# A change to a kernel

A Trainium2 kernel in raw Bass. Each change is traced through the code before it is run; then its result is given, and at the end why.

## The inputs

From the reference program:

~~~python
D_MODEL = 1024
BATCH = 1
SEQ = 2048
DEPTH = 1
DEC_BATCH = 8
DEC_SEQ = 4
PAST_LEN = 4096
PAGE_SIZE = 128
HEAD_DIM = 64
A_HEADS = 4
A_KV_HEADS = 2
A_WINDOW = 128
B_HEADS = 6
B_PATTERNS = ((128, 1), (512, 4), (2048, 16))
B_WINDOW_MAX = 2048
C_HEADS = 6
DECAY_LORA = 64
AAA_LORA = 64
GATE_LORA = 128
D_FF = 4 * D_MODEL
Q_BLOCK = 128
RMS_EPS = 1e-5
GN_EPS = 64e-5
A_Q = A_HEADS * HEAD_DIM
A_KV = A_KV_HEADS * HEAD_DIM
B_W = B_HEADS * HEAD_DIM
C_W = C_HEADS * HEAD_DIM
C_PROJ = 3 * C_W + DECAY_LORA + AAA_LORA + GATE_LORA
IN_COLS = A_Q + 2 * A_KV + 3 * B_W + C_PROJ
MIX_W = A_Q + B_W + C_W
IN_SPLITS = (A_Q, A_Q + A_KV, A_Q + 2 * A_KV, A_Q + 2 * A_KV + B_W,
             A_Q + 2 * A_KV + 2 * B_W, A_Q + 2 * A_KV + 3 * B_W)
C_SPLITS = (C_W, 2 * C_W, 3 * C_W, 3 * C_W + DECAY_LORA, 3 * C_W + DECAY_LORA + AAA_LORA)
kernel_name = 'hybrid_swa_sink_dilated_rwkv7_step'
~~~

The reference program's inputs, by name, type and shape:

~~~text
x_prompt: float32 [1, 2048, 1024]
x_sample: float32 [8, 4, 1024]
cache_a_k: float32 [1, 8, 128, 2, 64]
cache_a_v: float32 [1, 8, 128, 2, 64]
cache_b_k: float32 [1, 8, 2048, 6, 64]
cache_b_v: float32 [1, 8, 2048, 6, 64]
state_c_wkv: float32 [1, 8, 6, 64, 64]
state_c_shift: float32 [1, 8, 1408]
norm1_g: float32 [1, 1024]
norm2_g: float32 [1, 1024]
w_in: float32 [1, 1024, 3072]
w_out: float32 [1, 1024, 1024]
a_sink: float32 [1, 4]
c_mu: float32 [1, 1408]
c_w0: float32 [1, 384]
c_w2: float32 [1, 64, 384]
c_a0: float32 [1, 384]
c_a2: float32 [1, 64, 384]
c_g2: float32 [1, 128, 384]
c_k_k: float32 [1, 384]
c_k_a: float32 [1, 384]
c_r_k: float32 [1, 6, 64]
c_ln_w: float32 [1, 384]
c_ln_b: float32 [1, 384]
mlp_up: float32 [1, 1024, 4096]
mlp_down: float32 [1, 4096, 1024]
final_norm_g: float32 [1024]
~~~

## The kernel

This version passes the check below. Parts that the changes do not touch are left out, as marked.

~~~python
from contextlib import ExitStack
import numpy as np
import concourse.bass as bass
from concourse import mybir
F32 = mybir.dt.float32
F32R = mybir.dt.float32r
ACT = mybir.ActivationFunctionType
ALU = mybir.AluOpType
AX = mybir.AxisListType
P = 128
D = 1024
KC = D // P
SEQ, NB, NQ = 2048, 8, 4
NS = NB * NQ
T = SEQ + NS
TG = 416
NG = T // TG
HD = 64
FMB = 20
ZC0 = 9
NV = 512
EPS = 1e-5
class Scope:
    def __init__(self, nc, ctx, outer):
        self.nc, self.ctx, self.outer = nc, ctx, outer
    def sb(self, name, shape, dt=F32):
        return self.ctx.enter_context(self.nc.sbuf_tensor(name, shape, dt))
# ... lines 28 to 34 stand in the diff
        xh = s.sb("p1_xh", [P, KC, T], F32R)
        xl = s.sb("p1_xl", [P, KC, T], F32R)
        rs = s.sb("p1_rs", [P, TG])
        g = s.sb("p1_g", [P, KC])
        on = s.sb("p1_ones", [P, P])
        eps = s.sb("p1_eps", [P, 1])
        wr = s.sb("p1_wr", [P, KC, P])
# ... lines 42 to 44 left out
        with ExitStack() as start:
# ... lines 46 to 49 left out
        bank = [s.ps(f"p1_bank{i}", [P, 512]) for i in range(NG)]
        sbank = s.ps("p1_sum", [P, 512])
        vbank = [s.ps(f"p1_vbank{i}", [P, NV]) for i in range(2)]
        x_in = [s.sem(f"p1_x_in{i}") for i in range(2)]
        consts_in = s.sem("p1_consts_in")
# ... lines 55 to 70 left out
        tiles = [(P * i, P) for i in range(SEQ // P)] + [(SEQ, NS)]
# ... lines 72 to 74 left out
        cols = lambda gi: slice(gi * TG, (gi + 1) * TG)
# ... lines 76 to 78 left out
        block = ctx.enter_context(nc.Block())
        @block.sync
        def _(sp):
            def load_x(gi):
                if gi >= 2:
                    sp.wait_ge(h_low, gi - 1)
                sp.dma_start(xs[gi % 2][:, :, :], xT[:, :, cols(gi)]).then_inc(x_in[gi % 2], 16)
            load_x(0)
            sp.dma_start(on[:, :], ones).then_inc(consts_in, 16)
            sp.dma_start(g[:, :], g1).then_inc(consts_in, 16)
# ... lines 89 to 96 left out
            for n, (b, gi) in enumerate(start_order):
                sp.wait_ge(evac, n + 1)
                sp.dma_start(projT[b, :, cols(gi)], ob[n % NG][:, 0:TG]).then_inc(stored[n % NG], 16)
            sp.wait_ge(w_low, 3)
            sp.dma_start(wr[:, :, :], w_fm[3]).then_inc(w_in, 16)
            with sp.Fori(1, FMB // 2 - 1) as i:
                for j in range(2):
                    for gi in range(NG):
                        sp.wait_ge(evac, (2 * i + j) * NG + gi + 1)
                        sp.dma_start(projT[2 * i + j, :, cols(gi)], ob[gi][:, 0:TG]).then_inc(stored[gi], 16)
# ... lines 107 to 168 left out
        def _(act):
# ... lines 170 to 180 left out
            for gi in range(NG):
# ... lines 182 to 186 left out
                act.activation(rs[:, :], sbank[:, 0:TG], ACT.Sqrt, bias=eps[:, 0:1], scale=1.0 / D).then_inc(rooted, 1)
# ... lines 188 to 190 left out
                act.activation(xh[:, :, cols(gi)], xs[gi % 2][:, :, :], ACT.Copy).then_inc(h_high, 1)
                if gi == 0:
                    high_w(1, 1)
                for _ in (start_steps[gi - 1] if gi else []) + (start_steps[gi] if gi == NG - 1 else []):
# ... lines 195 to 197 left out
                    act.activation(ob[n % NG][:, 0:TG], bank[n % NG][:, 0:TG], ACT.Copy).then_inc(evac, 1)
# ... lines 199 to 201 left out
            def copy_block(i, j, more):
                for gi in range(NG):
                    act.wait_ge(stored[gi], (2 * i + j) * 16)
                    act.wait_ge(block_done, (2 * i + j) * NG + gi + 1)
                    act.activation(ob[gi][:, 0:TG], bank[gi][:, 0:TG], ACT.Copy).then_inc(evac, 1)
                    if gi == 0 and more:
                        high_w(2 * i + j + 1, 1 - j)
                    if gi < VP and not more:
                        act.wait_ge(w_in, (FMB + gi + 1) * 16)
                        act.activation(vpart(wvh, gi), wr[:, :, :].rearrange("p k n -> p (k n)"), ACT.Copy).then_inc(w_high, 1)
# ... lines 212 to 217 left out
        def _(dve):
# ... lines 219 to 223 left out
            dve.wait_ge(consts_in, 32)
            for gi in range(NG):
                dve.wait_ge(rooted, gi + 1)
                dve.reciprocal(rs[:, :], rs[:, :]).then_inc(norm_step, 1)
# ... lines 228 to 250 left out
            for t, (r0, n) in enumerate(tiles):
                dve.wait_ge(v_done, t + 1)
                dve.wait_ge(stored[t % NG], 16 * (FMB + t // NG))
                dve.tensor_copy(ob[t % NG][0:n, :], vbank[t % 2][0:n, :]).then_inc(v_evac, 1)
TQ = SEQ // P
SCALE = HD ** -0.5
A_PAIRS, B_PAIRS = 2, 3
PAIRS = A_PAIRS + B_PAIRS
# ... lines 259 to 343 stand in the diff
            for u in range(PAIRS):
                if u + 2 < PAIRS:
                    load(u + 2)
                sp.wait_ge(o_copied, TQ * (u + 1))
# ... lines 348 to 514 stand in the diff
A_WIN = 128
NKA = A_WIN + NQ + 1
def sample_attention(nc, outer, projT, vtok, kbT, vb, kaT, va, mask_b, mask_a, sink_a, ident, mixT):
    RB, RA = 6 * NQ, 4 * NQ
    NBUF = 3
    with ExitStack() as ctx:
        s = Scope(nc, ctx, outer)
# ... lines 522 to 528 left out
        kc = [s.sb(f"p3_kc{i}", [P, B_PAIRS, NKC]) for i in range(NBUF)]
        vc = [s.sb(f"p3_vc{i}", [P, NTB, 384]) for i in range(NBUF)]
# ... lines 531 to 535 left out
        idt = s.sb("p3_ident", [P, P])
        rw = [s.sb(f"p3_row{i}", [RB, NKB]) for i in range(2)]
        pr = [s.sb(f"p3_prob{i}", [RB, NKB]) for i in range(2)]
        mx = s.sb("p3_mx", [RB, NB, 4])
        st = s.sb("p3_st", [RB, NB, 4])
        pt = [s.sb(f"p3_pt{i}", [P, NTB + 1, RB]) for i in range(2)]
# ... lines 542 to 545 left out
        mo = s.sb("p3_mo", [P, PAIRS, NS])
        sbank = [s.ps(f"p3_s{i}", [P, 512]) for i in range(4)]
        tbank = s.ps("p3_t", [P, NTB + 1, RB])
        obank = s.ps("p3_o", [P, B_PAIRS, 8])
# ... lines 550 to 555 left out
        scored = s.sem("p3_scored")
        masked = s.sem("p3_masked")
        reduced = s.sem("p3_reduced")
        biased = s.sem("p3_biased")
        expd = s.sem("p3_expd")
        inverted = s.sem("p3_inverted")
        normed = s.sem("p3_normed")
        turned = s.sem("p3_turned")
        t_copied = s.sem("p3_t_copied")
        summed = s.sem("p3_summed")
        o_copied = s.sem("p3_o_copied")
# ... lines 567 to 573 left out
        block = ctx.enter_context(nc.Block())
# ... lines 575 to 582 left out
        def _(sp):
            for dst, src in consts:
                sp.dma_start(dst, src).then_inc(c_in, 16)
            for b in range(NB):
                if b == 2:
                    for dst, src in consts_a:
                        sp.dma_start(dst, src).then_inc(a_in, 16)
                if b >= NBUF:
                    sp.wait_ge(summed, b - NBUF + 1)
                sp.dma_start(kc[b % NBUF][:, :, :], kbT[b]).then_inc(cache_in[b % NBUF], 16)
                sp.dma_start(vc[b % NBUF][:, :, :], vb[b]).then_inc(cache_in[b % NBUF], 16)
            sp.wait_ge(o_copied, NB)
            sp.wait_ge(a_copied, 3)
            sp.dma_start(mixT[0:PAIRS, :, SEQ:T].rearrange("u p t -> p u t"), mo[:, :, :]).then_inc(stored, 16)
            sp.wait_ge(stored, 16)
        @block.tensor
        def _(pe):
# ... lines 600 to 654 left out
        def _(act):
            for b in range(NB):
                act.wait_ge(biased, b + 1)
                if b >= 2:
                    act.wait_ge(turned, b - 1)
                act.activation(pr[b % 2][:, :], rw[b % 2][:, :], ACT.Exp, bias=st[:, b, 1:2], scale=SCALE,
                               accum_out=st[:, b, 2:3]).then_inc(expd, 1)
                act.wait_ge(turned, b + 1)
                if b >= 2:
                    act.wait_ge(summed, b - 1)
                act.activation(pt[b % 2][:, 0:NTB, :], tbank[:, 0:NTB, :], ACT.Copy)
                act.activation(pt[b % 2][0:NQ, NTB, :], tbank[0:NQ, NTB, :], ACT.Copy).then_inc(t_copied, 1)
            act.wait_ge(a_step, 3)
            act.activation(ra[:, :, :], ra[:, :, :], ACT.Exp, scale=SCALE).then_inc(a_expd, 1)
# ... lines 669 to 683 left out
            def normalise(b):
                dve.wait_ge(expd, b + 1)
                dve.reciprocal(st[:, b, 3:4], st[:, b, 2:3]).then_inc(inverted, 1)
                dve.wait_ge(inverted, b + 1)
                dve.tensor_scalar(pr[b % 2][:, :], pr[b % 2][:, :], st[:, b, 3:4], None, ALU.mult).then_inc(normed, 1)
            def copy_out(b):
                dve.wait_ge(summed, b + 1)
                for h in range(2):
                    i = dve.tensor_copy(mo[half(h), A_PAIRS:PAIRS, NQ * b:NQ * (b + 1)],
                                        obank[half(h), :, NQ * h:NQ * (h + 1)])
                i.then_inc(o_copied, 1)
            def mask(b):
                dve.wait_ge(scored, b + 1)
                if b >= 2:
                    dve.wait_ge(expd, b - 1)
                for j, (c0, c1) in enumerate(((0, 512), (512, NKB))):
                    dve.tensor_tensor_reduce(rw[b % 2][:, c0:c1], sbank[2 * (b % 2) + j][0:RB, 0:c1 - c0], mb[:, c0:c1],
                                             1.0, -3.0e38, ALU.add, ALU.max, mx[:, b, j:j + 1]).then_inc(masked, 1)
                dve.wait_ge(masked, 2 * b + 2)
                dve.tensor_reduce(st[:, b, 0:1], mx[:, b, 0:2], AX.X, ALU.max).then_inc(reduced, 1)
                dve.wait_ge(reduced, b + 1)
                dve.tensor_scalar(st[:, b, 1:2], st[:, b, 0:1], -SCALE, None, ALU.mult).then_inc(biased, 1)
# ... lines 706 to 740 left out
    far = (i < 1536) & (i % 16 < NQ)
# ... lines 742 to 754 left out
    def __init__(self, sem):
        self.sem, self.number, self.count, self.rehearse = sem, {}, 0, True
# ... lines 757 to 769 left out
def rwkv(nc, outer, tag, sample, src, shift0, state0, cst, wts, mixT, col0, state_out):
    nb, nq = (NB, NQ) if sample else (1, 256)
    W = nb * nq
    C = NS if sample else 64
# ... lines 774 to 779 left out
    parts = [slice(0, C), slice(HD, HD + C)] if sample else [slice(0, P)]
# ... lines 781 to 805 left out
        w2 = s.sb(n_("w2"), [P, 384])
        g2 = s.sb(n_("g2"), [P, 384])
# ... lines 808 to 838 left out
        S = Steps(s.sem(n_("scalar_step")))
# ... lines 840 to 850 left out
        bank = lambda i, n, w: q[i][:, 0:n * w].rearrange("p (u w) -> p u w", u=n)
# ... lines 852 to 1244 left out
                V.done(e.tensor_tensor(S1[:, :, 0, :], S0[:, gc % 2, :, 0, :], bank(4, NP3, HD), ALU.add), ("sum", gc), seg)
# ... lines 1246 to 1349 left out
        for _, steps in walks:
            steps.rehearse, steps.count = False, 0
        block = ctx.enter_context(nc.Block())
# ... lines 1353 to 1376 left out
        def _(pe):
            pe.wait_ge(c_in, 16 * len(consts))
            pe.wait_ge(zeroed, 1)
            tensor_walk(pe)
        @block.scalar
        def _(act):
            act.wait_ge(c_in, 16 * len(consts))
            act.wait_ge(zeroed, 1)
            scalar_walk(act)
        @block.vector
        def _(dve):
            dve.wait_ge(c_in, 16 * len(consts))
            dve.memset(cc[:, 0:1], GN_EPS)
            if not sample:
                dve.memset(z[:, :, 0, 0:1], 0.0)
            dve.tensor_scalar(omka[:, :], par[:, KA:KA + 3], -1.0, 1.0, ALU.mult, ALU.add)
            for p in range(NP3):
                i = dve.tensor_scalar(rko[:, p, :], hones[:, :], pv(RK, p), None, ALU.mult)
            i.then_inc(zeroed, 1)
            dve.wait_ge(zeroed, 1)
            if sample:
                dve.memset(am[:, :, :, :].rearrange("p a b c -> p (a b c)"), 0.0).then_inc(zeroed, 1)
            else:
                dve.memset(S0[:, 0].rearrange("p a b v -> p (a b v)"), 0.0).then_inc(zeroed, 1)
            vector_walk(dve)
        @block.gpsimd
        def _(pool):
            pool.wait_ge(c_in, 16 * len(consts))
            pool_walk(pool)
# ... lines 1406 to 1417 left out
        out[tag + "I"] = tile(i == j, U)
# ... lines 1419 to 1427 left out
    tiles = [(P * i, P) for i in range(SEQ // P)] + [(SEQ, NS)]
# ... lines 1429 to 1435 left out
        idt = s.sb("p5_ident", [P, P])
# ... lines 1437 to 1447 left out
        consts_in = s.sem("p5_consts_in")
# ... lines 1449 to 1459 left out
        inverted = s.sem("p5_inverted")
        scaled = s.sem("p5_scaled")
        turned = s.sem("p5_turned")
# ... lines 1463 to 1465 left out
        block = ctx.enter_context(nc.Block())
# ... lines 1467 to 1502 left out
            def turn(t):
                if t == 0:
                    pe.wait_ge(consts_in, 32)
                n = tiles[t][1]
                pe.wait_ge(scaled, t + 1)
                if t:
                    pe.wait_ge(h_out, t)
                for k in range(KC):
                    tr = pe.transpose(tp[k // 4][:, k % 4, 0:n], xn[t % 2][0:n, k * P:(k + 1) * P], idt[0:n, 0:n])
                tr.then_inc(turned, 1)
# ... lines 1513 to 1572 left out
            def copy_out(t):
                n = tiles[t][1]
                dve.wait_ge(turned, t + 1)
                if t >= 2:
                    dve.wait_ge(h_stored[t % 2], 16 * (t // 2))
                for k in range(KC):
                    c = dve.tensor_scalar(ht[t % 2][:, k, 0:n], tp[k // 4][:, k % 4, 0:n], g[:, k:k + 1], None, ALU.mult)
                c.then_inc(h_out, 1)
# ... lines 1581 to 1596 left out
NSUP = FFB // SUP
# ... lines 1598 to 1605 left out
def mlp_half(nc, outer, tag, c0, groups, tiles, h2T, x2, w_up, w_dn, fg, y_out):
    W = sum(n for _, n in groups)
    ng, nt = len(groups), len(tiles)
    NU, ND = ng, (4 if 2 * nt % 4 == 0 else 3)
    with ExitStack() as ctx:
# ... lines 1611 to 1652 left out
        block = ctx.enter_context(nc.Block())
# ... lines 1654 to 1717 left out
        def _(act):
# ... lines 1719 to 1736 left out
            def body(sup, par=None):
                first = par is None and sup == 0
                last = par is None and sup == NSUP - 1
# ... lines 1740 to 1749 left out
                for j in range(SUP):
                    act.wait_ge(wd_in[j], (sup + 1) * 16)
                    act.activation(wdh[:, j], wdr[:, j], ACT.Copy).then_inc(wd_high, 1)
# ... lines 1753 to 1757 left out
            for a, (t0, n) in enumerate(tiles):
# ... lines 1759 to 1762 left out
                act.activation(for_junk, y[0:n, a, :], ACT.Square, accum_out=st[0:n, 0, a:a + 1]).then_inc(stat_step, 1)
                act.wait_ge(stat_step, 2 * a + 1)
                act.activation(st[0:n, 1, a:a + 1], st[0:n, 0, a:a + 1], ACT.Sqrt,
                               bias=eps[0:n, 0:1], scale=1.0 / D).then_inc(stat_step, 1)
        @block.vector
        def _(dve):
# ... lines 1769 to 1775 left out
            def low_u(sup, j, par, first):
                for g, (g0, n) in enumerate(groups):
# ... lines 1778 to 1782 left out
                    dve.tensor_tensor(sq[:, q, 0:n], r[:, q, 0:n], r[:, q, 0:n], ALU.mult).then_inc(u_sq, 1)
# ... lines 1784 to 1787 left out
            def normalise(a):
                n = tiles[a][1]
                dve.wait_ge(stat_step, 2 * a + 2)
                dve.reciprocal(st[0:n, 2, a:a + 1], st[0:n, 1, a:a + 1]).then_inc(norm_step, 1)
                dve.wait_ge(norm_step, 2 * a + 1)
                ys = y[0:n, a, :]
                dve.scalar_tensor_tensor(out=ys, in0=ys, scalar=st[0:n, 2, a:a + 1], in1=fgb[0:n, :],
                                         op0=ALU.mult, op1=ALU.mult).then_inc(norm_step, 1)
            def add_down(sup, first, last=False):
                if first:
                    dve.wait_ge(y_in, 16 * nt)
                for a, (t0, n) in enumerate(tiles):
                    for h in range(2):
# ... lines 1801 to 1805 left out
                        dve.tensor_tensor(ys, ys, db[b % ND][0:n, :], ALU.add).then_inc(y_added, 1)
                    if last and a >= 2:
                        normalise(a - 2)
            def body(sup, par=None):
                first = par is None and sup == 0
                last = par is None and sup == NSUP - 1
# ... lines 1812 to 1822 left out
            low_up(0, 0)
            for k in range(KC):
                low_h(k)
            dve.wait_ge(fg_in, 16)
            super_loop(dve, body)
            add_down(NSUP - 1, False, last=True)
# ... lines 1829 to 1845 stand in the diff
        out_project(nc, outer, mixT, A["x"], A["w_o"], A["g2"], A["cst_ident"], x2, h2T)
        tiles = [(P * i, P) for i in range(8)]
        mlp_half(nc, outer, "ma", 0, [(0, 512), (512, 512)], tiles, h2T, x2, A["w_up"], A["w_dn"], A["fg"], A["y"])
        mlp_half(nc, outer, "mb", SEQ // 2, [(0, 352), (352, 352), (704, 352)], tiles + [(SEQ // 2, NS)], h2T, x2,
                 A["w_up"], A["w_dn"], A["fg"], A["y"])
def kernel(**inputs):
    import concourse.bacc as bacc
    from concourse.bass_utils import run_bass_kernel_spmd as run
    I = {k: np.asarray(v) for k, v in inputs.items()}
    nc = bacc.Bacc("TRN2", target_bir_lowering=False, num_devices=1)
    arrays, A = {}, {}
    def give(name, a):
        a = np.ascontiguousarray(a)
        arrays[name] = a
        A[name] = nc.dram_tensor(name, a.shape, mybir.dt.from_np(a.dtype), kind="ExternalInput").ap()
    cols = lambda a, n: a.reshape(n, P).T
# ... lines 1862 to 1875 left out
    give("sink_a", np.broadcast_to(np.repeat(I["a_sink"][0], NQ)[:, None, None], (4 * NQ, NB, 1)))
    give("lora", np.concatenate([I["c_w2"][0], I["c_a2"][0]], 0))
    give("c_g2", I["c_g2"][0])
    give("cst_par", np.concatenate([cols(I["c_mu"][0], NZ)] + [cols(I[k][0].reshape(-1), NP3) for k in
                                   ("c_w0", "c_a0", "c_k_k", "c_k_a", "c_ln_w", "c_ln_b", "c_r_k")], 1))
    order = sample_order()
    kb = I["cache_b_k"][0][:, order[:NKC]].reshape(NB, NKC, B_PAIRS, P)
    give("kbT", kb.transpose(0, 3, 2, 1))
    give("vb", I["cache_b_v"][0][:, order[:NKC]].reshape(NB, NTB, P, 384).transpose(0, 2, 1, 3))
    give("kaT", I["cache_a_k"][0].reshape(NB, A_WIN, P).transpose(2, 0, 1))
# ... lines 1886 to 1895 stand in the diff
        A[name] = nc.dram_tensor("out_" + name, shape, F32, kind="ExternalOutput").ap()
    decoder_trunk(nc, A)
    r = run(nc, [arrays], core_ids=[0]).results[0]
    y, projT, vtok = r["out_y"], r["out_projT"], r["out_vtok"]
    def rows(blocks, lo, hi, *shape):
        return np.ascontiguousarray(projT[blocks][:, :, lo:hi].transpose(2, 0, 1)).reshape(*shape)
    def values(c0, c1, lo, hi, *shape):
        return np.ascontiguousarray(vtok[lo:hi, c0:c1]).reshape(*shape)
    def state(a, n):
        return np.ascontiguousarray(a.reshape(2, HD, NP3, n, HD).transpose(3, 2, 0, 4, 1)).reshape(1, n, 6, HD, HD)
# ... lines 1906 to 1914 left out
~~~

## The check

Each version is built for the chip and then run in the instruction-level simulator with its race detector on. The run must end, and the outputs must be finite and agree with the reference within bounds. A version can fail by a data race, a semaphore race, a deadlock, NaN or inf, wrong values, a read of memory that it has not written, or a refusal by the build. The simulator fills memory that was never written with NaN and refuses most reads of bytes that still belong to an earlier tile. The race detector takes semaphore waits and drains, with what follows from them, as order. Queue order serves between TensorE's matmuls and transposes, except in the row-tile case below; on another engine it does not order a compute instruction's write after an earlier compute instruction's read, whatever the distance. It also counts as data races, when nothing orders them, two engines on one PSUM bank and 32-partition quadrant, reads included; two matmuls from different row tiles of one tiling mode into one bank and quadrant; and two Pool instructions in which different Q7 cores both read or both write the same 16 partitions, the cores being counted from each operand's start partition. A wait on an engine's compute instruction covers its earlier compute instructions. Most reads of SBUF or PSUM bytes last written under another tensor's name are refused, padding included.

## Change 1, to the kernel above

~~~diff
--- before.py
+++ after.py
@@ -28,7 +28,19 @@
     def ps(self, name, shape):
         return self.ctx.enter_context(self.nc.psum_tensor(name, shape, F32))
     def sem(self, name):
-        return self.outer.enter_context(self.nc.semaphore(name))
+        handle = self.outer.enter_context(self.nc.semaphore(name))
+        self.outer.held.append(handle)
+        return handle
+class Era(ExitStack):
+    def __init__(self, nc):
+        super().__init__()
+        self.nc, self.held = nc, []
+    def clear(self):
+        with self.nc.Block() as block:
+            @block.sync
+            def _(sp):
+                for handle in self.held:
+                    sp.sem_clear(handle)
 def project(nc, outer, xT, g1, ones, w_fm, w_v, projT, vtok):
     with ExitStack() as ctx:
         s = Scope(nc, ctx, outer)
@@ -259,85 +271,117 @@
 QB = [0, 1, 3, 4, 5]
 KB = [2, 2, 6, 7, 8]
 LAG = 2
-def prompt_attention(nc, outer, projT, vtok, strip_a, strip_b, sinks, ident, mixT):
-    jobs = [(u, t, h) for u in range(PAIRS) for t in range(TQ) for h in range(2)]
-    first_block = lambda u, t: max(0, t - 1) if u < A_PAIRS else 0
-    groups, done_groups = [], []
-    for u, t, h in jobs:
-        b0 = first_block(u, t)
-        groups.append([(b, min(4, t + 1 - b)) for b in range(b0, t + 1, 4)])
-        done_groups.append((done_groups[-1] if done_groups else 0) + len(groups[-1]))
-    before = lambda n: done_groups[n] - len(groups[n])
+NCL = 4
+CQ = P // NCL
+CK = SEQ // NCL
+def prompt_attention(nc, outer, projT, vtok, mask_w, mask_0, sinks, ident, mixT):
+    tiles = [(u, t) for u in range(PAIRS) for t in range(TQ)]
+    NM, NJ = len(tiles), 2 * len(tiles)
+    far = lambda u, t: 0 if u < A_PAIRS else t // NCL + 1
+    near = lambda t: 1 if t == 0 else 2
+    width = lambda u, t: P * (far(u, t) + near(t))
+    banks = []
+    for u, t in tiles:
+        banks.append([(0, far(u, t) * P, width(u, t))] if width(u, t) <= 512 else
+                     [(0, far(u, t) * P, far(u, t) * P), (far(u, t) * P, 0, width(u, t) - far(u, t) * P)])
+    bank_before = [2 * sum(len(b) for b in banks[:m]) for m in range(NM + 1)]
+    groups, group_before = [], [0]
+    for u, t in tiles:
+        f, c = far(u, t), far(u, t) + near(t)
+        chunks = list(range(f, c)) + list(range(f))
+        ng = -(-c // 4)
+        cut = [c * i // ng for i in range(ng + 1)]
+        for h in range(2):
+            groups.append([chunks[a:b] for a, b in zip(cut, cut[1:])])
+            group_before.append(group_before[-1] + ng)
+    by_dve = lambda c: (c + 1) // 2
+    by_act = lambda c: c // 2
     with ExitStack() as ctx:
         s = Scope(nc, ctx, outer)
-        q = [s.sb(f"p2_q{i}", [P, 2, SEQ]) for i in range(2)]
+        qr = s.sb("p2_qr", [P, SEQ])
+        q = [s.sb(f"p2_q{i}", [P, SEQ]) for i in range(2)]
         k = [s.sb(f"p2_k{i}", [P, SEQ]) for i in range(2)]
+        kc = [s.sb(f"p2_kc{i}", [P, SEQ]) for i in range(2)]
         v = [s.sb(f"p2_v{i}", [P, TQ, P]) for i in range(2)]
+        vc = [s.sb(f"p2_vc{i}", [P, NCL, NCL, P]) for i in range(2)]
         mo = [s.sb(f"p2_mo{i}", [P, SEQ]) for i in range(2)]
-        sa = s.sb("p2_strip_a", [P, 2 * P])
-        sbm = s.sb("p2_strip_b", [P, SEQ])
+        mw = s.sb("p2_mask_w", [P, NCL, CK + 2 * P])
+        m0 = s.sb("p2_mask_0", [P, 2 * P])
         idt = s.sb("p2_ident", [P, P])
         sink = s.sb("p2_sink", [P, 4])
         sink8 = s.sb("p2_sink8", [P, 4])
-        row = [s.sb(f"p2_row{i}", [P, SEQ]) for i in range(3)]
-        pt = s.sb("p2_pt", [P, 4, 4, P])
-        mx = s.sb("p2_mx", [P, 2, 4])
-        mr = s.sb("p2_mr", [P, 2])
-        nb = s.sb("p2_nb", [P, 4])
-        den = s.sb("p2_den", [P, 4])
-        sex = s.sb("p2_sex", [P, 4])
-        rec = s.sb("p2_rec", [P, 4])
+        RW, PW = 4, 6
+        row = [s.sb(f"p2_row{i}", [P, 1 + CK + 2 * P]) for i in range(RW)]
+        prob = [s.sb(f"p2_prob{i}", [P, 1 + CK + 2 * P]) for i in range(PW)]
+        NPT = 6
+        pt = s.sb("p2_pt", [P, NPT, 4, P])
+        mx = s.sb("p2_mx", [P, 8, 2])
+        nb = s.sb("p2_nb", [P, 8])
+        den = s.sb("p2_den", [P, 8])
+        rec = s.sb("p2_rec", [P, 8])
         on = s.sb("p2_on", [P, 2, P])
-        sbank = [s.ps(f"p2_s{i}", [P, 512]) for i in range(3)]
+        NSB = 4
+        sbank = [s.ps(f"p2_s{i}", [P, 512]) for i in range(NSB)]
         tbank = [s.ps(f"p2_t{i}", [P, 4, P]) for i in range(2)]
-        obank = [s.ps(f"p2_o{i}", [P, P]) for i in range(2)]
+        obank = s.ps("p2_o", [P, 4, HD])
         xbank = s.ps("p2_x", [P, P])
         consts_in = s.sem("p2_consts_in")
-        q_zeroed = s.sem("p2_q_zeroed")
-        pair_in = [s.sem(f"p2_pair_in{i}") for i in range(2)]
+        q_in = s.sem("p2_q_in")
+        k_in = [s.sem(f"p2_k_in{i}") for i in range(2)]
+        v_in = [s.sem(f"p2_v_in{i}") for i in range(2)]
+        q_sorted = s.sem("p2_q_sorted")
+        k_sorted = s.sem("p2_k_sorted")
         scored = s.sem("p2_scored")
         masked = s.sem("p2_masked")
-        reduced = s.sem("p2_reduced")
+        sunk = s.sem("p2_sunk")
         biased = s.sem("p2_biased")
-        sink_set = s.sem("p2_sink_set")
         expd = s.sem("p2_expd")
         turned = s.sem("p2_turned")
-        t_copied = s.sem("p2_t_copied")
+        v_copied = s.sem("p2_v_copied")
+        s_copied = s.sem("p2_s_copied")
         used = s.sem("p2_used")
-        summed_a = s.sem("p2_summed_a")
         inverted = s.sem("p2_inverted")
         normed = s.sem("p2_normed")
         o_turned = s.sem("p2_o_turned")
         o_copied = s.sem("p2_o_copied")
         m_stored = [s.sem(f"p2_m_stored{i}") for i in range(2)]
-        slots = []
-        for n in range(len(jobs) + LAG):
-            sizes = [len(groups[m]) for m in (n, n - LAG) if 0 <= m < len(jobs)]
-            slots += [(n, i) for i in range(max(sizes))]
         block = ctx.enter_context(nc.Block())
         hp = lambda h: slice(HD * h, HD * (h + 1))
+        cq = lambda g: slice(CQ * g, CQ * (g + 1))
+        first = lambda u: u * TQ
+        kv_dmas = lambda u: (2, 1) if u < A_PAIRS else (1, 1 + NCL)
+        k_value = lambda u: 16 * sum(kv_dmas(w)[0] for w in range(u % 2, u + 1, 2))
+        v_value = lambda u: 16 * sum(kv_dmas(w)[1] for w in range(u % 2, u + 1, 2))
         @block.sync
         def _(sp):
             def load(u):
+                if u:
+                    sp.wait_ge(q_sorted, u)
+                sp.dma_start(qr[:, :], projT[QB[u], :, 0:SEQ]).then_inc(q_in, 16)
                 if u >= 2:
-                    sp.wait_ge(used, done_groups[2 * TQ * (u - 1) - 1])
-                sem = pair_in[u % 2]
-                for h in range(2):
-                    sp.dma_start(q[u % 2][hp(h), h, :], projT[QB[u], hp(h), 0:SEQ]).then_inc(sem, 16)
+                    sp.wait_ge(scored, bank_before[first(u - 1)])
+                    if u - 2 >= A_PAIRS:
+                        sp.wait_ge(k_sorted, u - 1 - A_PAIRS)
                 if u < A_PAIRS:
                     for h in range(2):
-                        sp.dma_start(k[u % 2][hp(h), :], projT[KB[u], hp(u), 0:SEQ]).then_inc(sem, 16)
-                    for h in range(2):
-                        sp.dma_start(v[u % 2][:, :, hp(h)],
-                                     vtok[0:SEQ, hp(u)].rearrange("(t p) c -> p t c", p=P)).then_inc(sem, 16)
+                        sp.dma_start(k[u % 2][hp(h), :], projT[KB[u], hp(u), 0:SEQ]).then_inc(k_in[u % 2], 16)
                 else:
-                    sp.dma_start(k[u % 2][:, :], projT[KB[u], :, 0:SEQ]).then_inc(sem, 16)
-                    c = P * (u - A_PAIRS + 1)
+                    sp.dma_start(k[u % 2][:, :], projT[KB[u], :, 0:SEQ]).then_inc(k_in[u % 2], 16)
+                if u >= 2:
+                    sp.wait_ge(used, group_before[2 * first(u - 1)])
+                if u < A_PAIRS:
+                    sp.dma_start(v[u % 2][:, :, 0:HD],
+                                 vtok[0:SEQ, hp(u)].rearrange("(t p) c -> p t c", p=P)).then_inc(v_in[u % 2], 16)
+                else:
+                    cols = slice(P * (u - A_PAIRS + 1), P * (u - A_PAIRS + 2))
                     sp.dma_start(v[u % 2][:, :, :],
-                                 vtok[0:SEQ, c:c + P].rearrange("(t p) c -> p t c", p=P)).then_inc(sem, 16)
+                                 vtok[0:SEQ, cols].rearrange("(t p) c -> p t c", p=P)).then_inc(v_in[u % 2], 16)
+                    for b in range(NCL):
+                        sp.dma_start(vc[u % 2][:, b, :, :], vtok[b * CK:(b + 1) * CK, cols]
+                                     .rearrange("(c g) d -> c g d", g=NCL)).then_inc(v_in[u % 2], 16)
             load(0)
-            sp.dma_start(sa[:, :], strip_a).then_inc(consts_in, 16)
-            sp.dma_start(sbm[:, :], strip_b).then_inc(consts_in, 16)
+            sp.dma_start(mw[:, :, :], mask_w).then_inc(consts_in, 16)
+            sp.dma_start(m0[:, :], mask_0).then_inc(consts_in, 16)
             sp.dma_start(idt[:, :], ident).then_inc(consts_in, 16)
             sp.dma_start(sink[:, :], sinks).then_inc(consts_in, 16)
             load(1)
@@ -348,167 +392,251 @@
                 sp.dma_start(mixT[u, :, 0:SEQ], mo[u % 2][:, :]).then_inc(m_stored[u % 2], 16)
             sp.wait_ge(m_stored[0], 16 * 3)
             sp.wait_ge(m_stored[1], 16 * 2)
-        n_dma = [6 if u < A_PAIRS else 4 for u in range(PAIRS)]
-        pair_value = [16 * sum(n_dma[w] for w in range(u % 2, u + 1, 2)) for u in range(PAIRS)]
+        @block.gpsimd
+        def _(pool):
+            for u in range(PAIRS):
+                pool.wait_ge(q_in, 16 * (u + 1))
+                if u >= 2:
+                    pool.wait_ge(scored, bank_before[first(u - 1)])
+                pool.tensor_copy(q[u % 2][:, :].rearrange("p (t g i) -> p t g i", g=NCL, i=CQ),
+                                 qr[:, :].rearrange("p (t i g) -> p t g i", g=NCL, i=CQ)).then_inc(q_sorted, 1)
+                if u >= A_PAIRS:
+                    pool.wait_ge(k_in[u % 2], k_value(u))
+                    pool.tensor_copy(kc[u % 2][:, :].rearrange("p (g s) -> p g s", g=NCL),
+                                     k[u % 2][:, :].rearrange("p (s g) -> p g s", g=NCL)).then_inc(k_sorted, 1)
         @block.tensor
         def _(pe):
-            pe.wait_ge(consts_in, 64)
-            pe.wait_ge(q_zeroed, 4)
-            def score(n, i):
-                u, t, h = jobs[n]
-                b, nb_ = groups[n][i]
-                c = before(n) + i
-                if c >= 3:
-                    pe.wait_ge(masked, c - 2)
-                pe.matmul(sbank[c % 3][:, 0:nb_ * P], q[u % 2][:, h, t * P:(t + 1) * P],
-                          k[u % 2][:, b * P:(b + nb_) * P], start=True, stop=True).then_inc(scored, 1)
+            def score(m):
+                u, t = tiles[m]
+                f, nn = far(u, t), near(t)
+                if t == 0:
+                    pe.wait_ge(q_sorted, u + 1)
+                    pe.wait_ge(k_in[u % 2], k_value(u))
+                    if f:
+                        pe.wait_ge(k_sorted, u + 1 - A_PAIRS)
+                c = bank_before[m]
+                split = len(banks[m]) == 2
+                for h in range(2):
+                    b = c + h
+                    if b >= NSB:
+                        pe.wait_ge(masked, b - NSB + 1)
+                    o = 0 if split else f * P
+                    mm = pe.matmul(sbank[b % NSB][:, o:o + nn * P], q[u % 2][hp(h), t * P:(t + 1) * P],
+                                   k[u % 2][hp(h), (t + 1 - nn) * P:(t + 1) * P], start=True, stop=True)
+                    if split or not f:
+                        mm.then_inc(scored, 1)
+                for g in range(NCL if f else 0):
+                    for h in range(2):
+                        b = c + h + (2 if split else 0)
+                        if g == 0 and split:
+                            pe.wait_ge(masked, b - NSB + 1)
+                        mm = pe.matmul(sbank[b % NSB][cq(g), 0:f * P], q[u % 2][hp(h), t * P + CQ * g:t * P + CQ * (g + 1)],
+                                       kc[u % 2][hp(h), g * CK:g * CK + f * P], start=True, stop=True)
+                        if g == NCL - 1:
+                            mm.then_inc(scored, 1)
             def turn(n, i):
-                b, nb_ = groups[n][i]
-                at = before(n) + i
+                at = group_before[n] + i
                 if i == 0:
                     pe.wait_ge(expd, n + 1)
                 if at >= 2:
-                    pe.wait_ge(t_copied, at - 1)
-                c0 = (b - groups[n][0][0]) * P
-                for j in range(nb_):
-                    tr = pe.transpose(tbank[at % 2][:, j, :], row[n % 3][:, c0 + j * P:c0 + (j + 1) * P], idt[:, :])
+                    if at % 2 == 0:
+                        pe.wait_ge(v_copied, by_dve(at - 1))
+                    else:
+                        pe.wait_ge(s_copied, by_act(at - 1))
+                for j, c in enumerate(groups[n][i]):
+                    tr = pe.transpose(tbank[at % 2][:, j, :], prob[n % PW][:, 1 + c * P:1 + (c + 1) * P], idt[:, :])
                 tr.then_inc(turned, 1)
             def times_v(n, i):
-                u, t, h = jobs[n]
-                b, nb_ = groups[n][i]
-                c = before(n) + i
-                if i == 0 and n >= 2:
-                    pe.wait_ge(normed, n - 1)
-                pe.wait_ge(t_copied, c + 1)
-                for j in range(nb_):
-                    mm = pe.matmul(obank[n % 2][:, :], pt[:, c % 4, j, :], v[u % 2][:, b + j, :],
-                                   start=(i == 0 and j == 0), stop=(b + j == t))
+                m, h = divmod(n, 2)
+                u, t = tiles[m]
+                f = far(u, t)
+                at = group_before[n] + i
+                if i == 0:
+                    if n >= 4:
+                        pe.wait_ge(normed, n - 3)
+                    if h == 0 and t == 0:
+                        pe.wait_ge(v_in[u % 2], v_value(u))
+                if at % 2 == 0:
+                    pe.wait_ge(v_copied, by_dve(at + 1))
+                else:
+                    pe.wait_ge(s_copied, by_act(at + 1))
+                vh = slice(0, HD) if u < A_PAIRS else hp(h)
+                last = groups[n][-1][-1]
+                for j, c in enumerate(groups[n][i]):
+                    if c >= f:
+                        mm = pe.matmul(obank[:, n % 4, :], pt[:, at % NPT, j, :], v[u % 2][:, t + 1 - near(t) + c - f, vh],
+                                       start=(c == f), stop=(c == last))
+                    else:
+                        for g in range(NCL):
+                            mm = pe.matmul(obank[cq(g), n % 4, :], pt[:, at % NPT, j, cq(g)], vc[u % 2][:, c, g, vh],
+                                           start=False, stop=(c == last))
                 mm.then_inc(used, 1)
             def turn_out(m):
                 pe.wait_ge(normed, 2 * m + 2)
                 if m:
                     pe.wait_ge(o_copied, m)
                 pe.transpose(xbank[:, :], on[:, m % 2, :], idt[:, :]).then_inc(o_turned, 1)
+            pe.wait_ge(consts_in, 64)
             pending = None
-            for n, i in slots:
-                if i == 0 and n < len(jobs) and jobs[n][1:] == (0, 0):
-                    u = jobs[n][0]
-                    pe.wait_ge(pair_in[u % 2], pair_value[u])
-                if n < len(jobs) and i < len(groups[n]):
-                    score(n, i)
-                if 0 <= n - LAG < len(jobs) and i < len(groups[n - LAG]):
-                    turn(n - LAG, i)
-                    if pending:
-                        times_v(*pending)
-                    pending = (n - LAG, i)
-                if i == 0 and n - LAG >= 2 and (n - LAG) % 2 == 0:
-                    turn_out((n - LAG) // 2 - 1)
+            for m in range(NM + LAG):
+                if m < NM:
+                    score(m)
+                if m >= LAG:
+                    for n in (2 * (m - LAG), 2 * (m - LAG) + 1):
+                        for i in range(len(groups[n])):
+                            turn(n, i)
+                            if pending:
+                                times_v(*pending)
+                            pending = (n, i)
+                        if n % 2 == 0 and m > LAG:
+                            turn_out(m - LAG - 1)
             times_v(*pending)
-            turn_out(len(jobs) // 2 - 1)
+            turn_out(NM - 1)
         @block.scalar
         def _(act):
+            def exp(n):
+                u, t = tiles[n // 2]
+                w = width(u, t)
+                act.wait_ge(biased, n + 1)
+                if n >= PW:
+                    act.wait_ge(turned, group_before[n - PW + 1])
+                if n >= 8:
+                    act.wait_ge(inverted, n - 7)
+                lo = 0 if u < A_PAIRS else 1
+                act.activation(prob[n % PW][:, lo:1 + w], row[n % RW][:, lo:1 + w], ACT.Exp, bias=nb[:, n % 8:n % 8 + 1],
+                               scale=SCALE, accum_out=den[:, n % 8:n % 8 + 1]).then_inc(expd, 1)
+            def copy_group(n, i):
+                at = group_before[n] + i
+                if at % 2 == 0:
+                    return
+                act.wait_ge(turned, at + 1)
+                if at >= NPT:
+                    act.wait_ge(used, at - NPT + 1)
+                w = len(groups[n][i])
+                act.activation(pt[:, at % NPT, 0:w, :], tbank[at % 2][:, 0:w, :], ACT.Copy).then_inc(s_copied, 1)
+            def normalise(n):
+                m, h = divmod(n, 2)
+                act.wait_ge(inverted, n + 1)
+                act.wait_ge(used, group_before[n + 1])
+                if m >= 2:
+                    act.wait_ge(o_turned, m - 1)
+                act.activation(on[:, m % 2, hp(h)], obank[:, n % 4, :], ACT.Copy,
+                               scale=rec[:, n % 8:n % 8 + 1]).then_inc(normed, 1)
             act.wait_ge(consts_in, 64)
-            for n, (u, t, h) in enumerate(jobs):
-                act.wait_ge(biased, n + 1)
-                if n >= 4:
-                    act.wait_ge(normed, n - 3)
-                w = (t + 1 - groups[n][0][0]) * P
-                ex = act.activation(row[n % 3][:, 0:w], row[n % 3][:, 0:w], ACT.Exp, bias=nb[:, n % 4:n % 4 + 1],
-                                    scale=SCALE, accum_out=den[:, n % 4:n % 4 + 1])
-                ex.then_inc(expd, 1)
-                if u < A_PAIRS:
-                    act.activation(sex[:, n % 4:n % 4 + 1], sink[:, 2 * u + h:2 * u + h + 1], ACT.Exp,
-                                   bias=nb[:, n % 4:n % 4 + 1]).then_inc(sink_set, 1)
-        @block.gpsimd
-        def _(pool):
-            for h in range(2):
-                pool.memset(q[1][hp(1 - h), h, :], 0.0).then_inc(q_zeroed, 1)
+            for m in range(NM + LAG):
+                for h in range(2):
+                    if m < NM:
+                        exp(2 * m + h)
+                    if m >= LAG:
+                        n = 2 * (m - LAG) + h
+                        for i in range(len(groups[n])):
+                            copy_group(n, i)
+                            if i == 0 and n:
+                                normalise(n - 1)
+            normalise(NJ - 1)
         @block.vector
         def _(dve):
-            for h in range(2):
-                dve.memset(q[0][hp(1 - h), h, :], 0.0).then_inc(q_zeroed, 1)
-            dve.wait_ge(consts_in, 64)
-            dve.tensor_scalar(sink8[:, :], sink[:, :], 1.0 / SCALE, None, ALU.mult).then_inc(reduced, 1)
-            def mask(n, i):
-                u, t, h = jobs[n]
-                b0 = groups[n][0][0]
-                strip = sa if u < A_PAIRS else sbm
-                off = (1 if u < A_PAIRS else TQ - 1) - t
-                if i == 0 and n >= 3:
-                    dve.wait_ge(turned, done_groups[n - 3])
-                b, nb_ = groups[n][i]
-                c = before(n) + i
-                dve.wait_ge(scored, c + 1)
-                dve.tensor_tensor_reduce(row[n % 3][:, (b - b0) * P:(b - b0 + nb_) * P], sbank[c % 3][:, 0:nb_ * P],
-                                         strip[:, (b + off) * P:(b + off + nb_) * P], 1.0, -3.0e38, ALU.add, ALU.max,
-                                         mx[:, n % 2, i:i + 1]).then_inc(masked, 1)
+            def sinks_of(u):
+                for i in range(RW):
+                    n = 2 * first(u) + i
+                    if n >= RW:
+                        dve.wait_ge(expd, n - RW + 1)
+                    z = dve.tensor_copy(row[n % RW][:, 0:1], sink8[:, 2 * u + n % 2:2 * u + n % 2 + 1])
+                z.then_inc(sunk, 1)
+            def mask(m):
+                u, t = tiles[m]
+                c, f, w = bank_before[m], far(u, t), width(u, t)
+                parts = banks[m][::-1]
+                for i, (o, _, ww) in enumerate(parts):
+                    for h in range(2):
+                        n = 2 * m + h
+                        b = c + 2 * i + h
+                        if i == 0 and n >= RW:
+                            dve.wait_ge(expd, n - RW + 1)
+                        dve.wait_ge(scored, b + 1)
+                        if t == 0:
+                            mk = m0[:, 2 * P - w:2 * P]
+                        else:
+                            mk = mw[:, t % NCL, (NCL - f) * P + o:(NCL - f) * P + o + ww]
+                        dve.tensor_tensor_reduce(row[n % RW][:, 1 + o:1 + o + ww], sbank[b % NSB][:, 0:ww], mk,
+                                                 1.0, -3.0e38, ALU.add, ALU.max, mx[:, n % 8, i:i + 1]).then_inc(masked, 1)
             def bias(n):
-                u, t, h = jobs[n]
-                dve.wait_ge(masked, done_groups[n])
-                dve.tensor_reduce(mr[:, n % 2:n % 2 + 1], mx[:, n % 2, 0:len(groups[n])], AX.X, ALU.max).then_inc(reduced, 1)
-                dve.wait_ge(reduced, n + 2)
-                if n >= 4:
-                    dve.wait_ge(expd, n - 3)
-                    if jobs[n - 4][0] < A_PAIRS:
-                        dve.wait_ge(sink_set, n - 3)
+                m, h = divmod(n, 2)
+                u, t = tiles[m]
+                split = len(banks[m]) == 2
+                dve.wait_ge(masked, bank_before[m] + (2 if split else 0) + h + 1)
+                if n >= 8:
+                    dve.wait_ge(expd, n - 7)
                 if u < A_PAIRS:
-                    dve.tensor_scalar(nb[:, n % 4:n % 4 + 1], mr[:, n % 2:n % 2 + 1], sink8[:, 2 * u + h:2 * u + h + 1],
-                                      -SCALE, ALU.max, ALU.mult).then_inc(biased, 1)
+                    other = sink8[:, 2 * u + h:2 * u + h + 1]
+                elif split:
+                    other = mx[:, n % 8, 1:2]
                 else:
-                    dve.tensor_scalar(nb[:, n % 4:n % 4 + 1], mr[:, n % 2:n % 2 + 1], -SCALE, None,
-                                      ALU.mult).then_inc(biased, 1)
+                    other = mx[:, n % 8, 0:1]
+                dve.tensor_scalar(nb[:, n % 8:n % 8 + 1], mx[:, n % 8, 0:1], other, -SCALE,
+                                  ALU.max, ALU.mult).then_inc(biased, 1)
             def copy_group(n, i):
-                b, nb_ = groups[n][i]
-                c = before(n) + i
-                dve.wait_ge(turned, c + 1)
-                if c >= 4:
-                    dve.wait_ge(used, c - 3)
-                dve.tensor_copy(pt[:, c % 4, 0:nb_, :], tbank[c % 2][:, 0:nb_, :]).then_inc(t_copied, 1)
-            def normalise(n):
-                u, t, h = jobs[n]
-                a = n % 4
-                if u < A_PAIRS:
-                    dve.wait_ge(sink_set, n + 1)
-                    dve.wait_ge(expd, n + 1)
-                    dve.tensor_tensor(den[:, a:a + 1], den[:, a:a + 1], sex[:, a:a + 1], ALU.add).then_inc(summed_a, 1)
-                    dve.wait_ge(summed_a, n + 1)
-                dve.reciprocal(rec[:, a:a + 1], den[:, a:a + 1]).then_inc(inverted, 1)
-                dve.wait_ge(inverted, n + 1)
-                dve.wait_ge(used, done_groups[n])
-                m = n // 2
-                if m >= 2:
-                    dve.wait_ge(o_turned, m - 1)
-                dve.tensor_scalar(on[:, m % 2, hp(h)], obank[n % 2][:, hp(h)], rec[:, a:a + 1], None, ALU.mult).then_inc(normed, 1)
+                at = group_before[n] + i
+                if at % 2:
+                    return
+                dve.wait_ge(turned, at + 1)
+                if at >= NPT:
+                    dve.wait_ge(used, at - NPT + 1)
+                w = len(groups[n][i])
+                dve.tensor_copy(pt[:, at % NPT, 0:w, :], tbank[at % 2][:, 0:w, :]).then_inc(v_copied, 1)
+            def invert(n):
+                dve.wait_ge(expd, n + 1)
+                if n >= 8:
+                    dve.wait_ge(normed, n - 7)
+                dve.reciprocal(rec[:, n % 8:n % 8 + 1], den[:, n % 8:n % 8 + 1]).then_inc(inverted, 1)
             def copy_out(m):
-                u, t, _ = jobs[2 * m]
+                u, t = tiles[m]
                 dve.wait_ge(o_turned, m + 1)
                 if t == 0 and u >= 2:
                     dve.wait_ge(m_stored[u % 2], 16 * (u // 2))
-                dve.tensor_copy(mo[u % 2][:, t * P:(t + 1) * P], xbank[:, :]).then_inc(o_copied, 1)
-            for n, i in slots:
-                if n < len(jobs) and i < len(groups[n]):
-                    mask(n, i)
-                    if i == len(groups[n]) - 1:
-                        bias(n)
-                if 0 <= n - LAG < len(jobs) and i < len(groups[n - LAG]):
-                    copy_group(n - LAG, i)
-                if i == 0 and 0 <= n - LAG - 1:
-                    normalise(n - LAG - 1)
-                if i == 0 and n - LAG >= 2 and (n - LAG) % 2 == 0:
-                    copy_out((n - LAG) // 2 - 1)
-            normalise(len(jobs) - 1)
-            copy_out(len(jobs) // 2 - 1)
-def strips():
-    def strip(blocks, offset):
-        dist = np.arange(P)[:, None] + (blocks - 1) * P - np.arange(blocks * P)[None, :]
-        return offset(dist)
-    return strip(2, offset_a).astype(np.float32), strip(TQ, offset_b).astype(np.float32)
+                dve.tensor_copy(mo[u % 2][:, t * P:(t + 1) * P].rearrange("p (i g) -> p g i", g=NCL),
+                                xbank[:, :].rearrange("p (g i) -> p g i", g=NCL)).then_inc(o_copied, 1)
+            dve.wait_ge(consts_in, 64)
+            dve.tensor_scalar(sink8[:, :], sink[:, :], 1.0 / SCALE, None, ALU.mult).then_inc(sunk, 1)
+            dve.wait_ge(sunk, 1)
+            for m in range(NM + LAG):
+                if m < NM:
+                    u, t = tiles[m]
+                    if t == 0 and u < A_PAIRS:
+                        sinks_of(u)
+                    mask(m)
+                    bias(2 * m)
+                    bias(2 * m + 1)
+                if m >= LAG:
+                    for h in range(2):
+                        n = 2 * (m - LAG) + h
+                        invert(n)
+                        for i in range(len(groups[n])):
+                            copy_group(n, i)
+                        if h == 0 and m > LAG:
+                            copy_out(m - LAG - 1)
+            copy_out(NM - 1)
+def prompt_masks():
+    p = np.arange(P)
+    g, i = p[:, None] // CQ, p[:, None] % CQ
+    col = np.arange(P)[None, :]
+    both = np.arange(2 * P)[None, :]
+    close = offset_a(P + NCL * i + g - both)
+    far = []
+    for r in range(NCL):
+        e = (NCL - 1) * P + CQ * r + i - np.arange(CK)[None, :]
+        far.append(np.concatenate([offset_far(NCL * e), close], 1))
+    first = np.concatenate([offset_far(NCL * (i - col)), close[:, P:]], 1)
+    return np.stack(far, 1).astype(np.float32), first.astype(np.float32)
 def offset_a(dist):
     return np.where((dist >= 0) & (dist <= 128), 0.0, -1e30)
+def offset_count(dist, patterns):
+    count = sum(((dist >= 0) & (dist <= win) & (dist % d == 0)).astype(np.float64) for win, d in patterns)
+    return np.where(count > 0, np.log(np.maximum(count, 1)) / SCALE, -1e30)
 def offset_b(dist):
-    count = sum(((dist >= 0) & (dist <= win) & (dist % d == 0)).astype(np.float64)
-                for win, d in ((128, 1), (512, 4), (2048, 16)))
-    return np.where(count > 0, np.log(np.maximum(count, 1)) / SCALE, -1e30)
+    return offset_count(dist, ((128, 1), (512, 4), (2048, 16)))
+def offset_far(dist):
+    return offset_count(dist, ((512, 4), (2048, 16)))
 NKC = 896
 NKB = NKC + NQ
 NTB = NKC // P
@@ -1829,17 +1957,19 @@
             normalise(nt - 2)
             normalise(nt - 1)
 def decoder_trunk(nc, A):
-    with ExitStack() as outer:
-        mixT = nc.dram_tensor("mixT", (KC, P, T), F32).ap()
-        x2 = nc.dram_tensor("x2", (T, D), F32).ap()
-        h2T = nc.dram_tensor("h2T", (KC, P, T), F32).ap()
-        cst = {k[4:]: v for k, v in A.items() if k.startswith("cst_")}
-        wts = {"w2": A["lora"], "g2": A["c_g2"]}
+    mixT = nc.dram_tensor("mixT", (KC, P, T), F32).ap()
+    x2 = nc.dram_tensor("x2", (T, D), F32).ap()
+    h2T = nc.dram_tensor("h2T", (KC, P, T), F32).ap()
+    cst = {k[4:]: v for k, v in A.items() if k.startswith("cst_")}
+    wts = {"w2": A["lora"], "g2": A["c_g2"]}
+    with Era(nc) as outer:
         project(nc, outer, A["xT"], A["g1"], A["cst_ones"], A["w_fm"], A["w_v"], A["projT"], A["vtok"])
-        prompt_attention(nc, outer, A["projT"], A["vtok"], A["cst_strip_a"], A["cst_strip_b"], A["sinks"],
+        prompt_attention(nc, outer, A["projT"], A["vtok"], A["cst_mask_w"], A["cst_mask_0"], A["sinks"],
                          A["cst_ident"], mixT)
         sample_attention(nc, outer, A["projT"], A["vtok"], A["kbT"], A["vb"], A["kaT"], A["va"], A["cst_mask_b"],
                          A["cst_mask_a"], A["sink_a"], A["cst_ident"], mixT)
+        outer.clear()
+    with Era(nc) as outer:
         zc, mixC = A["projT"][ZC0:FMB], mixT[PAIRS:KC]
         rwkv(nc, outer, "cp", False, zc, None, None, cst, wts, mixC, 0, A["state_p"])
         rwkv(nc, outer, "cs", True, zc, A["shift0"], A["state0"], cst, wts, mixC, SEQ, A["state_s"])
@@ -1886,10 +2016,10 @@
     give("va", I["cache_a_v"][0].reshape(NB, A_WIN, P).transpose(1, 0, 2))
     give("shift0", I["state_c_shift"][0].reshape(NB, NZ, P).transpose(2, 1, 0)[..., None])
     give("state0", I["state_c_wkv"][0].reshape(NB, NP3, 2, HD, HD).transpose(2, 4, 1, 0, 3).reshape(P, NP3, NB, HD))
-    strip_a, strip_b = strips()
+    mask_w, mask_0 = prompt_masks()
     mask_b, mask_a = sample_masks()
     for name, a in dict(rwkv_constants(), ones=np.ones((P, P), np.float32), ident=np.eye(P, dtype=np.float32),
-                        strip_a=strip_a, strip_b=strip_b, mask_b=mask_b, mask_a=mask_a).items():
+                        mask_w=mask_w, mask_0=mask_0, mask_b=mask_b, mask_a=mask_a).items():
         give("cst_" + name, a)
     for name, shape in (("y", (T, D)), ("projT", (FMB, P, T)), ("vtok", (T, NV)), ("state_p", (P, NP3, 1, HD)),
                         ("state_s", (P, NP3, NB, HD))):
~~~

### Trace

1. Hunks in order.
- `Scope.sem` records handles in `outer.held`; new `Era.clear` issues `sp.sem_clear` on each.
- `prompt_attention` head: new `banks`, `groups`, `bank_before`, `group_before`; SBUF `qr`, `kc`, `vc`, `mw`, `m0`, `row` (4), `prob` (6), `pt` (6 slots); `sbank` grows to 4; `obank` becomes one tensor `[P, 4, HD]`; new semaphores; `load` rewritten.
- Engine bodies: Pool sorts q and k; PE `score`, `turn`, `times_v`; ScalarE takes `exp`, odd `copy_group` and `normalise`; DVE `sinks_of`, `mask`, `bias`, `invert`; new masks.
- `decoder_trunk`: two `Era`s with `outer.clear()` between them.
- `kernel`: `mask_w`, `mask_0` replace the strips.

2. Space. PSUM: 4 `sbank` + 2 `tbank` + `obank` (4·64·4 = 1024 B) + `xbank` (512 B). That is 8 banks if each small tensor takes its own. SBUF in KiB: `qr` 8, `q`, `k`, `kc`, `v`, `vc`, `mo` 16 each (96), `mw` 12, `row`+`prob` 10×3076 B ≈ 30, `pt` 12, rest about 3. About 161 KiB, well under 208.

3. Index tables for u = 0. `far` = 0. Tile 0 has width 128, later tiles 256, so one bank entry each and `bank_before[m]` = 2m. Chunks are at most 2, `ng` = 1, so `group_before[n]` = n and `at` = n. For u ≥ 2, t = 15: far 4, near 2, width 768, split, 6 chunks in two groups of 3.

4. Loads on SP. Can `load(2)` overwrite `qr` early? `sp.wait_ge(q_sorted, u)` holds it until Pool's copy u−1 is done. `k[0]` reload waits `scored >= bank_before[16]` = 32, all scores of u = 0. The `v[0]` reload waits `used >= group_before[32]` = 32. `load(2)` is issued before the store of u = 0, and its waits depend only on u = 0 work and `q_sorted` 2, so no cycle forms. `k_value(2)` = 16·(2+1) = 48 and `v_value(2)` = 16·(1+5) = 96 match the increments. For u < 2 only `v[:, :, 0:HD]` is written and `vh = slice(0, HD)` reads only that.

5. Pool. Both copies are SBUF to SBUF over partitions 0–127, so each core stays on its own 16 partitions. The `kc[0]` write for u = 4 follows `scored >= bank_before[first(3)]`, which covers the reads by u = 2.

6. Scores. h = 0 uses `q[hp(0)]` (rows 0–63) and h = 1 rows 64–127: two row tiles. They write banks `b % 4` with b = c + h, so within a tile the banks differ. Does bank 0 always stay with row tile 0? `c` is always even, so even banks take h = 0 and odd banks h = 1; the split case adds 2 and keeps parity. Reuse waits `masked >= b − 3`; for m = 2, b = 4, that is 1, the mask read of bank 0. In the unsplit far case near and far matmuls share a bank with `start=True` on disjoint columns; these clear bits, not data, and nothing accumulates. `scored` counts per tile: 2 unsplit, 4 split, equal to `bank_before` steps.

7. `row` and the sink column. `sinks_of(0)` writes `row[0..3][:, 0:1]` with no wait on `sunk` by ScalarE. Is `exp(0)` ordered after it? `exp` waits `biased >= 1`, a later DVE instruction, and a wait on an engine's compute instruction covers its earlier compute instructions. `mask` rewrites `row[n % 4]` after `expd >= n − 3`. Closed by those two lines, and for `sinks_of(1)` by its own `expd` wait.

8. `tbank` and `pt`. Even `at` uses `tbank[0]` with DVE, odd uses `tbank[1]` with ScalarE. `turn` at `at` = 2 waits `v_copied >= by_dve(1)` = 1, the copy of at = 0; at = 3 waits `s_copied >= by_act(2)` = 1. `times_v` at = 1 waits `s_copied >= by_act(2)` = 1, correct. `pt` reuse waits `used >= at − 5`.

9. `obank`. The old code had two tensors, `obank[n % 2]`; the new one is a single 1024-byte tensor, half of one 2 KiB bank, with four slots on all 128 partitions. Writer: `pe.matmul(obank[:, n % 4, :], ...)`. Reader: `act.activation(on[:, m % 2, hp(h)], obank[:, n % 4, :], ACT.Copy, ...)`. The Trainium skill, "PSUM — Partial Sum Buffer", states that two engines on one bank and quadrant collide even at disjoint columns. So is ScalarE's read of slot 0 ordered against PE's write of slot 1?

PE order from m = 2: `score(2)`, `turn(0)`, `turn(1)`, `times_v(0)`, `score(3)`, `turn(2)`, `times_v(1)`, `turn_out(0)`.
ScalarE order at m = 2: `exp(4)`, `copy_group(0)` (even, returns), `exp(5)`, `copy_group(1)`, `normalise(0)`; then at m = 3 `exp(6)`, `normalise(1)`.

- Is `normalise(0)` after `times_v(1)`? Its waits are `inverted >= 1` and `used >= group_before[1]` = 1, which is `times_v(0)` only. Earlier ScalarE waits are `turned >= 2` and `biased >= 6`. The DVE behind `inverted` 1 has waited at most `scored >= 6`, from `score(2)`. None of these reaches `times_v(1)`.
- Is `times_v(1)` after `normalise(0)`? The `normed` wait is under `if n >= 4`, so none applies. It waits `s_copied >= 1`, from `copy_group(1)`, which precedes `normalise(0)`. `turn(2)` waits `expd >= 3` and `v_copied >= 1`; `score(3)` waits `masked >= 4`. The DVE copy behind `v_copied` 1 follows `invert(0)`, whose `normed` wait starts at n = 8. The first PE wait on `normed` is in `turn_out(0)`, after `times_v(1)`.

Neither order exists. Both instructions are released around `copy_group(1)`: a PE write to columns 64–127 and a ScalarE read of columns 0–63 of the same bank, on all four quadrants. This is a bank conflict at u = 0, t = 0. In later trips `pe.wait_ge(normed, n - 3)` guards only the same slot four jobs back, so the conflict of `times_v(n+1)` with `normalise(n)` is not removed by it.

10. Accumulation in `obank`. Each job opens with `start=(c == f)`, and near chunks come first in `chunks`. Jobs run one after another on PE, so job n+1's start clears bits only after job n's last matmul; data stays readable. The sums are unaffected.

11. `on` and `xbank`. `normalise` waits `o_turned >= m − 1` before rewriting `on[m % 2]`; `turn_out` waits `normed >= 2m + 2` and `o_copied >= m`. At the end `turn_out(79)` needs `normed` 160, given by `normalise(NJ - 1)`.

12. `Era.clear`. It runs in its own block after `sample_attention`. Whether the block boundary orders the clears against earlier waits rests on builder lines that are not given. It comes two phases after step 9 in any case.

13. Weighing. The counts of steps 4 to 8 close, with no cycle before tile 0's `times_v(1)`. The detector goes by order and not by timing, so the unordered pair of step 9 is found on every schedule, in the first tile of `prompt_attention`. A semaphore fault at the clear or a mask error would come later. A refusal by the build would come earlier, but no operand in the printed lines breaks a stated rule. The forecast is a data race on the `p2_o` bank.

Verdict before the run: it fails with a data race (chance of passing: 5 in 100).

### Result

The version failed with a data race.

~~~text
PsumBankConflict: PSUM bank conflict (core 0): PE WRITE(p2_o) and the earlier Activation READ(p2_o) both use PSUM bank 6, partitions 0-31, and nothing orders them: the earlier instruction is Activation instruction #147 and engine PE is only synchronized with Activation instructions through #146.
Prior Instruction I-5317 : ACT Activation wait:S[p2_used]>=1 out=[dt.float32@p2_on_set:[[256, 128], [1, 64]]] in=[dt.float32@p2_o_set:[[256, 128], [1, 64]], 0, dt.float32@p2_rec_set:[[8, 128], [1, 1]], 0] func=ActivationFunctionType.Copy  update:S[p2_normed]++1
Current Instruction I-1769 :  PE Matmult wait:S[p2_s_copied]>=1 out=[dt.float32@p2_o_set+64:[[256, 128], [1, 64]]] in=[dt.float32@p2_v0_set:[[2048, 128], [1, 64]], dt.float32@p2_pt_set+512:[[3072, 128], [1, 128]]] start_tensor_calc=True stop_tensor_calc=True tile_size=(128, 128) tile_position=(0, 0)  update:S[p2_used]++1
~~~

## Trying a fix

Step 9 of the trace found this. I-5317 is ScalarE's `normalise(0)` after `used` 1; I-1769 is PE's `times_v(1)` after `s_copied` 1. In bank 6, each job's first matmul must wait for every earlier job's `normed`, not only its slot's.

~~~diff
--- before.py
+++ after.py
@@ -453,6 +453,6 @@
                 at = group_before[n] + i
                 if i == 0:
-                    if n >= 4:
-                        pe.wait_ge(normed, n - 3)
+                    if n:
+                        pe.wait_ge(normed, n)
                     if h == 0 and t == 0:
                         pe.wait_ge(v_in[u % 2], v_value(u))
~~~

`times_v(n)` now follows `normalise(n - 1)`, which already follows job n-1's last matmul through `used`; reads and writes of `p2_o` alternate. The new risk is a cycle, but `normalise(n - 1)` needs only `turn(n, 0)` and work queued before `times_v(n, 0)`, also where job n has two groups. All eight PSUM banks stay as they were. What remains is a hidden fault later, in the semaphore clear or in unprinted lines. Chance of passing: 80 in 100.

The patched version passed the check.

The run confirms the cure in the simulator; the patched version was not run on a chip. `pe.wait_ge(normed, n)` orders each job's first matmul after the earlier jobs' reads, and `used` orders each read after its job's matmuls. It gives up the overlap of `times_v(n)` with `normalise(n - 1)`. Alternating jobs over two accumulator banks would be another place to mend, but `sbank`, `tbank`, `obank` and `xbank` already take eight, so one would have to be freed.

## Why change 1 failed

The deciding rule is in the Trainium skill, "PSUM — Partial Sum Buffer": two engines on one bank and quadrant collide even at disjoint columns.

Before the change, neighbouring jobs had separate tensors, `obank[n % 2]`, and PE waited `normed >= n - 1` before it reused one.

On a chip the harm comes whenever the two accesses overlap: the same page reports error 1004 and wrong data for colliding reads.

The trace in hindsight. Step 9 decided it, and its numbers hold: `score(3)` waits `masked` at 3 and 4 for b = 6 and 7, and the trace gives the stronger of the two, `masked >= 4`. Step 4 is false where it says that the waits of `load(2)` depend only on work of u = 0 and `q_sorted` 2. `used` 32 comes from `times_v(31, 0)`, which PE issues after `score(16)` to `score(18)`, and these also need the k load of u = 1. `load(1)` is issued before `load(2)`, so there is still no cycle. Step 12 rested on builder lines that are not printed; the patched version keeps `outer.clear()` unchanged, so the checker accepts it, which settles nothing about the chip. The doubts in step 13 about a build refusal and the masks are settled for the simulator: the build went through, and the patched version leaves `prompt_masks` unchanged.

To carry over. When a change packs several accumulator slots into one PSUM tensor that fits in a bank, check each engine's accesses to one slot against every other engine's accesses to any other slot on the same 32-partition quadrants, since a wait that guards only reuse of the same slot leaves the bank unguarded.
